# A change to a kernel

A Trainium2 kernel in Tile. Each change is traced through the code before it is run; then its result is given, and at the end why.

## The inputs

From the reference program:

~~~python
D_MODEL = 1024
BATCH = 1
SEQ = 256
DEPTH = 2
CTX_LEN = 256
GRID_W = 64
Q_BLOCK = 128
ROPE_THETA = 10000.0
NORM_EPS = 1e-6
HY_WIDTH = D_MODEL // 4
HY_SHORT = 3
HY_EMB = 33
HY_FILTER_HIDDEN = 64
HY_FAST_DECAY = 0.3
HY_SLOW_DECAY = 1.5
HY_DECAY_TARGET = 1e-2
DIFF_HEADS = 4
DIFF_WIDTH = D_MODEL // 4
DIFF_V_DIM = DIFF_WIDTH // DIFF_HEADS
DIFF_QK_DIM = DIFF_V_DIM // 2
GQA_HEAD_DIM = 64
GQA_WIDTH = D_MODEL // 2
GQA_HEADS = GQA_WIDTH // GQA_HEAD_DIM
GQA_KV_HEADS = GQA_HEADS // 4
GQA_REP = GQA_HEADS // GQA_KV_HEADS
MIX_WIDTH = HY_WIDTH + DIFF_WIDTH + GQA_WIDTH
OFF_DQ = 3 * HY_WIDTH
OFF_DK = OFF_DQ + 2 * DIFF_HEADS * DIFF_QK_DIM
OFF_DV = OFF_DK + 2 * DIFF_HEADS * DIFF_QK_DIM
OFF_GQ = OFF_DV + DIFF_WIDTH
OFF_GK = OFF_GQ + GQA_WIDTH
OFF_GV = OFF_GK + GQA_KV_HEADS * GQA_HEAD_DIM
IN_COLS = OFF_GV + GQA_KV_HEADS * GQA_HEAD_DIM
IN_SPLITS = [OFF_DQ, OFF_DK, OFF_DV, OFF_GQ, OFF_GK, OFF_GV]
D_FF = 256 * math.ceil(8 * D_MODEL / 3 / 256)
~~~

The reference program's inputs, by name, type and shape:

~~~text
x: float32 [1, 256, 1024]
c: float32 [1, 1024]
ctx: float32 [1, 256, 1024]
c_ctx: float32 [1024]
w_ada: float32 [2, 1024, 6144]
b_ada: float32 [2, 6144]
g_mix: float32 [2, 1024]
g_ffn: float32 [2, 1024]
w_in: float32 [2, 1024, 2304]
w_out: float32 [2, 1024, 1024]
hy_conv_w: float32 [2, 3, 768]
hy_conv_b: float32 [2, 768]
hy_w1: float32 [2, 33, 64]
hy_b1: float32 [2, 64]
hy_w2: float32 [2, 64, 64]
hy_b2: float32 [2, 64]
hy_w3: float32 [2, 64, 512]
hy_freq: float32 [2, 64]
hy_skip: float32 [2, 256]
diff_lq1: float32 [2, 32]
diff_lk1: float32 [2, 32]
diff_lq2: float32 [2, 32]
diff_lk2: float32 [2, 32]
diff_subln: float32 [2, 64]
gqa_qnorm: float32 [2, 64]
gqa_knorm: float32 [2, 64]
ffn_wg: float32 [1, 1024, 2816]
ffn_wu: float32 [1, 1024, 2816]
ffn_wd: float32 [1, 2816, 1024]
moe_router: float32 [1, 1024, 8]
moe_wg: float32 [1, 8, 1024, 3584]
moe_wu: float32 [1, 8, 1024, 3584]
moe_wd: float32 [1, 8, 3584, 1024]
g_final: float32 [1024]
~~~

## The kernel

This version passes the check below. Parts that the changes do not touch are left out, as marked.

~~~python
import math
from contextlib import ExitStack
import numpy as np
import concourse.bass as bass
import concourse.tile as tile
from concourse import mybir
from concourse._compat import with_exitstack
F32 = mybir.dt.float32
F32R = mybir.dt.float32r
I32 = mybir.dt.int32
AF = mybir.ActivationFunctionType
OP = mybir.AluOpType
AX = mybir.AxisListType
PSUM = bass.MemoryType.PSUM
D = 1024
KC = D // 128
SEQ = 256
DEPTH = 2
HY = 256
DFF = 2816
NE = 8
DFFE = 3584
EPS = 1e-6
DH, DQK, DV = 4, 32, 64
GH, GKV, GD = 8, 2, 64
OFF_DQ, OFF_DK, OFF_DV, OFF_GQ, OFF_GK = 768, 1024, 1280, 1536, 2048
R_CW, R_CB, R_SKIP, R_SUB, R_B1, R_B2, R_FREQ, R_GM, R_GF, R_BA = 0, 18, 24, 26, 27, 28, 29, 30, 38, 46
R_ALL = 94
MAGIC = 12582912.0
TWO_PI_HI = 6.28125
# ... lines 31 to 43 stand in the diff
    V, S, G, PE = nc.vector, nc.scalar, nc.gpsimd, nc.tensor
    def show(name, ap):
        if dbg is not None and name in dbg:
            nc.sync.dma_start(dbg[name], ap)
    def show4(name, aps):
        if dbg is not None and name in dbg:
            for t, ap in enumerate(aps):
                nc.sync.dma_start(dbg[name][:, t], ap)
    dr = ctx.enter_context(tc.tile_pool(name="spill", bufs=1, space=bass.MemoryType.DRAM))
    kq = ctx.enter_context(tc.tile_pool(name="keep", bufs=1))
    pa = ExitStack()
    kp = pa.enter_context(tc.tile_pool(name="consts", bufs=1))
    psum = pa.enter_context(tc.tile_pool(name="psum", bufs=2, space=PSUM))
    def bank(group, dt=F32):
        return psum.tile([128, 512], dt, name="ps" + group, tag=group, bufs=4 if group == "a" else 2)
    def run(g):
        for _ in g:
            pass
    def merge(*streams):
        done = [0] * len(streams)
        while True:
            left = [(done[j] / n, j) for j, (_, n) in enumerate(streams) if done[j] < n]
            if not left:
                break
            j = min(left)[1]
            next(streams[j][0], None)
            done[j] += 1
        for g, _ in streams:
# ... lines 72 to 75 left out
    def fr(ap):
        return ap.bitcast(F32)
# ... lines 78 to 84 left out
    identr = kq.tile([128, 128], F32R, name="identr")
    V.tensor_copy(identr, kc1[:, 0:128])
    nhalf = kq.tile([128, 16], F32, name="nhalf")
    V.memset(nhalf, -0.5)
    cst = kp.tile([128, KC, 32], F32, name="cst")
    V.memset(cst, 0.0)
    rT, gn, lam = [], [], []
    for i in range(DEPTH):
        rT.append(kp.tile([128, 128], F32, name=f"rT{i}"))
        ps = bank("t")
        PE.transpose(ps[:, 0:128], rows[:, i], ident)
# ... lines 96 to 100 left out
    def head_params():
        nc.sync.dma_start(vecs, I["p_vecs"].rearrange("(o l) c -> o l c", o=1).to_broadcast([128, 2, 256]))
        nc.sync.dma_start(rope, I["k_rope"].rearrange("(t p) c -> p t c", p=128))
        for i in range(DEPTH):
            V.tensor_scalar(vecs[:, i, 0:64], vecs[:, i, 0:64], -GD ** -0.5, None, op0=OP.mult)
            gn.append(vecs[:, i, 0:128].rearrange("p (a d) -> p a d", a=2))
            lam.append(kp.tile([128, 1], F32, name=f"lam{i}"))
# ... lines 108 to 116 left out
    def filters():
        with tc.tile_pool(name="flt", bufs=1) as fp:
# ... lines 119 to 132 left out
            for j in range(4):
# ... lines 134 to 136 left out
                S.activation(t[:, 0], raw, AF.Copy)
                G.tensor_sub(t[:, 1], raw, fr(t[:, 0]))
                dft.append(t)
                yield
            a = feat
            for w, r in ((w1.rearrange("k l n -> k (l n)"), R_B1), (w2, R_B2)):
                ps = bank("s")
                PE.matmul(ps[:, 0:256], w, a, start=True, stop=True)
                y = fp.tile([128, 256], F32, name="y", tag="hh")
                k = fp.tile([128, 256], F32, name="k", tag="hl")
# ... lines 147 to 149 left out
                G.tensor_scalar(k, k, MAGIC, None, op0=OP.subtract)
# ... lines 151 to 156 left out
            for i in range(DEPTH):
                o = slice(64 * i, 64 * i + 64)
                hd = []
                for t in range(2):
                    ps = bank("s")
                    PE.matmul(ps, a[o, 128 * t:128 * t + 128], w3[o], start=True, stop=True)
                    hd.append(fp.tile([128, 512], F32, name="hd", tag="hd", bufs=2))
                    V.tensor_mul(hd[t], ps, dec[:, t])
                    yield
                Hf[i] = dr.tile([128, 2, 2, 256], F32, name=f"hf{i}")
                for j in range(2):
# ... lines 168 to 173 left out
                    hh = fp.tile([128, 2, 256], F32R, name="hh", tag="hh")
                    hl = fp.tile([128, 2, 256], F32R, name="hl", tag="hl")
# ... lines 176 to 189 left out
    wp = pa.enter_context(tc.tile_pool(name="w", bufs=2))
    wk = pa.enter_context(tc.tile_pool(name="wk", bufs=2))
    up = pa.enter_context(tc.tile_pool(name="up", bufs=1))
# ... lines 193 to 196 left out
    def wload(src, a, b, raw=None):
        raw = wraw(src, a, b) if raw is None else raw
        hi = wp.tile([128, a, b], F32R, name="whi", tag="whi")
        lo = wp.tile([128, a, b], F32R, name="wlo", tag="wlo")
# ... lines 201 to 203 left out
    def rows_k(w, c0, n, k0=0, k1=KC):
        return w[128 * k0:128 * k1, c0:c0 + n].rearrange("(k p) n -> p k n", p=128)
    def mm3(ps, l, r, first, last):
        PE.matmul(ps, l[0], r[0], start=first, stop=False)
        PE.matmul(ps, l[0], r[1], start=False, stop=False)
        PE.matmul(ps, l[1], r[0], start=False, stop=last)
    held, ada_tag = {}, ["t"]
# ... lines 211 to 225 left out
    def ada_cols(i, v, r=None, *pool, hbs=(0, 1)):
        yield from ada_part(i, v, *pool, hbs=hbs)
        adp = held.pop((i, v)) if 1 in hbs else held[i, v]
        ps = bank("t")
        k0, k1 = 4 * hbs[0], 4 * hbs[-1] + 4
# ... lines 231 to 252 left out
    def ada_sum(i, v, n, then, *args):
        acc = [wk.tile([128, D], F32, name="acc", tag="aTl" if s else "aTh") for s in range(n)]
        for k in range(KC):
            for hb in range(2):
                sl = slice(512 * hb, 512 * hb + 512)
                raw = wk.tile([128, 512], F32, name="raw", tag="t2k", bufs=4)
                c0 = D * v + 512 * hb
# ... lines 260 to 269 left out
    def sum_cols(i, v, acc, ones, r=None):
        n = len(acc)
        ps = bank("t")
# ... lines 273 to 293 left out
    def load_x(s):
        xs = [wk.tile([128, D], F32, name="xn", tag="aTl" if s else "aTh") for _ in range(2)]
# ... lines 296 to 298 left out
    def normed(H, s, xs=None):
        ss = wk.tile([128, 2, 2], F32, name="ss", tag="ss", bufs=2)
        rs = wk.tile([128, 2], F32, name="rs", tag="rs", bufs=2)
        if xs is None:
            srcs = H[2 * s:2 * s + 2]
            xs = [wk.tile([128, D], F32, name="xn", tag="aTl" if s else "aTh") for _ in range(2)]
        else:
            srcs = xs
        for hb in range(2):
            for t in range(2):
                sq = wk.tile([128, 512], F32, name="sq", tag="e", bufs=5)
# ... lines 310 to 317 left out
        ps = bank("ts"[k2 % 2])
# ... lines 319 to 333 left out
        for s, xs in enumerate(xss):
            for k2 in range(KC // 2):
                modulate(s, turn_x(xs, k2), k2, col_a, col_b, uh, ul)
    def xblock(u, w, c0, n, tiles, take, pst=None, done=0):
# ... lines 338 to 340 left out
        for k0 in range(done, KC, kc):
            hi, lo = wload(rows_k(w, c0, n, k0, k0 + kc), kc, n)
# ... lines 343 to 365 left out
    def evac(dst, src):
        evac_n[0] += 1
        if evac_n[0] % 2:
            S.activation(dst, src, AF.Copy)
        else:
            V.tensor_copy(dst, src)
# ... lines 372 to 383 left out
        ps = bank("t")
        for c in range(nk):
            PE.transpose(ps[:, 128 * c:128 * c + 128], a[:, 128 * c:128 * c + 128], ident)
        at = half_of("aTh")
# ... lines 388 to 403 left out
    def mixer(i, u, streams, pools, begun, first, extra):
# ... lines 405 to 408 left out
        def take_dqk(t, ps):
# ... lines 410 to 424 left out
            for g in range(0 if isq else 2, 4):
# ... lines 426 to 428 left out
                dst = (qT if g < 2 else kT)[:, 4 * (g % 2):4 * (g % 2) + 4, 128 * t:128 * t + 128]
# ... lines 430 to 497 left out
        def head_norm(src, nh, t, j):
            sq = wk.tile([128, nh, GD], F32, name="hsq", tag="t2k", bufs=4)
            ss = wk.tile([128, nh], F32, name="hss", tag=f"hss{j}", bufs=2)
# ... lines 501 to 512 left out
        def take_gq(g):
            def take(t, ps):
                r = head_norm(ps[:, 0:256].rearrange("p (h d) -> p h d", d=GD), 4, t, 0)
                st = wk.tile([128, 4, 2, GD], F32R, name="gst", tag="e", bufs=5)
                S.activation(st[:, :, 0], r, AF.Copy)
                V.tensor_sub(st[:, :, 1], r, fr(st[:, :, 0]))
                sf = st.rearrange("p h a d -> p h (a d)")
                ps = bank("t", F32R)
                for m in range(4):
                    PE.transpose(ps[:, 128 * m:128 * m + 128], sf[:, m], identr)
                evac(qg[0][:, 4 * g:4 * g + 4, 128 * t:128 * t + 128], fr(ps).rearrange("p (m q) -> p m q", q=128))
# ... lines 524 to 552 left out
        def hy_blocks():
            for grp in (2, 1, 0):
                pst = [bank("a") for _ in range(2)]
                for k0 in (0, 4):
                    hi, lo = wload(rows_k(w, 256 * grp, 256, k0, k0 + 4), 4, 256)
# ... lines 558 to 577 left out
        qg.append(ap_.tile([128, GH, ntok], F32R, name="qg", tag="X1"))
# ... lines 579 to 649 left out
                    t = [wk.tile([128, streams, 256], F32, name="pt", tag="t2k", bufs=4) for _ in range(2)]
# ... lines 651 to 674 left out
        def diff_norm():
            on = wk.tile([128, 4, 256], F32, name="on", tag="st", bufs=1)
            for t in range(nq):
                p3 = od[:, t].rearrange("p (h d) -> p h d", d=64)
                sq = wk.tile([128, DH, 64], F32, name="dsq", tag="t2k", bufs=4)
                ss = wk.tile([128, DH], F32, name="dss", tag="dss", bufs=2)
# ... lines 681 to 702 left out
    def project(y, w, nq, gate, H):
        for hb in range(2):
            pst = [bank("a") for _ in range(nq)]
            order = (4, 6, 2, 0)
            for k0 in order:
                hi, lo = wload(rows_k(w, 512 * hb, 512, k0, k0 + 2), 2, 512)
# ... lines 709 to 722 left out
    def dense_ffn(u, gate, H, ap_):
        FT = DFF // 128
        half = FT // 2
        for fh in range(2):
            hh = ap_.tile([128, half, 512], F32R, name="hh", tag="hh")
            hl = ap_.tile([128, half, 512], F32R, name="hl", tag="hl")
            for f0 in range(0, half, 2):
                nf = min(2, half - f0)
                c0 = 128 * (fh * half + f0)
                kc = 1024 // (128 * nf)
                pst = [(bank("a"), bank("a")) for _ in range(nf)]
                for k0 in range(0, KC, kc):
                    ws = [wload(rows_k(I[n][0], c0, 128 * nf, k0, k0 + kc), kc, 128 * nf)
                          for n in ("ffn_wg", "ffn_wu")]
                    for j in range(nf):
                        cs = slice(128 * j, 128 * j + 128)
                        for ps, w in zip(pst[j], ws):
                            for k in range(kc):
                                mm3(ps, (w[0][:, k, cs], w[1][:, k, cs]), (u[0][:, k0 + k], u[1][:, k0 + k]),
                                    k0 + k == 0, k0 + k == KC - 1)
                        yield
                for j in range(nf):
                    pg, pu = pst[j]
                    sg = wk.tile([128, 512], F32, name="sg", tag="t2k", bufs=4)
                    S.activation(sg, pg, AF.Silu)
                    V.tensor_mul(sg, sg, pu)
                    S.activation(hh[:, f0 + j], sg, AF.Copy)
                    V.tensor_sub(hl[:, f0 + j], sg, fr(hh[:, f0 + j]))
            for hb in range(2):
                pst = [bank(g) for g in "stst"]
                for f0 in range(0, half, 2):
                    nf = min(2, half - f0)
                    r0 = 128 * (fh * half + f0)
                    hi, lo = wload(I["ffn_wd"][0][r0:r0 + 128 * nf, 512 * hb:512 * hb + 512]
                                   .rearrange("(k p) n -> p k n", p=128), nf, 512)
                    for t in range(4):
                        tk = slice(128 * t, 128 * t + 128)
                        for j in range(nf):
                            mm3(pst[t], (hh[:, f0 + j, tk], hl[:, f0 + j, tk]), (hi[:, j], lo[:, j]),
                                f0 + j == 0, f0 + j == half - 1)
                    yield
                for t in range(4):
                    residual(pst[t], t, hb, gate[t // 2], H)
    def new_u():
        uh = up.tile([128, KC, 512], F32R, name="uh", tag="uh")
        ul = up.tile([128, KC, 512], F32R, name="ul", tag="ul")
        return uh, ul
    def gates(i, v, n, pool):
        gts = [pool.tile([128, D], F32, name="gt", tag=f"gt{s}") for s in range(n)]
# ... lines 772 to 774 left out
    def begin():
        pst = {t: bank("a") for t in range(4)}
        def products(ts, ws):
            for t in ts:
                tk = slice(128 * t, 128 * t + 128)
                for k in range(4):
                    hi, lo = [x[:, k % 2] for x in ws[k // 2]]
                    mm3(pst[t], (u[0][:, k, tk], u[1][:, k, tk]), (hi, lo), k == 0, False)
        ET = mybir.EngineType
        with tc.tile_pool(name="start", bufs=1) as stp, tc.manual_schedule(
                engines={ET.PE, ET.Activation, ET.DVE, ET.SP}):
# ... lines 786 to 795 left out
            raws = [wraw(rows_k(I["w_in"][0], OFF_DQ, 512, k0, k0 + 2), 2, 512) for k0 in (0, 2)]
# ... lines 797 to 812 left out
    H = hp = None
    for i in range(DEPTH):
        last = i == DEPTH - 1
        n = 1 if last else 2
        u = new_u()
        if H is None:
            begun = begin()
        else:
            norm_T(cols[i, 1], cols[i, 0], *u, [normed(H, s) for s in range(2)])
        show(f"u{i}", fr(u[0]))
        with ExitStack() as mx:
            def pools(name):
                return mx.enter_context(tc.tile_pool(name=f"{name}{i}", bufs=1))
            y = mixer(i, u, n, pools, begun if i == 0 else None, ((filters(), 18),) if i == 0 else (),
                      () if last else ((ada_cols(i, 3), AP + 1),
                                       (chain(ada_cols(i, 4, R_GF), ada_part(i, 2)), 2 * AP + 1)))
        if H is None:
            hp = ctx.enter_context(tc.tile_pool(name="res", bufs=1, side="right"))
            H = []
            for j, nm in enumerate(("x", "ctx")):
                h = hp.tile([128, 2, D], F32, name="H", tag=f"H{j}")
                S.dma_start(h, I[nm].rearrange("o (t p) d -> p (o t) d", p=128))
                H += [h[:, 0], h[:, 1]]
        with tc.tile_pool(name=f"prj{i}", bufs=1) as gp:
            gt = [held.pop((i, 2))] if last else gates(i, 2, n, gp)
            run(project(y, I["w_out"][i], 2 * n, gt, H))
        show4(f"h{i}", H)
        if not last:
            u = new_u()
            norm_T(cols[i, 4], cols[i, 3], *u, [normed(H, s) for s in range(2)])
            with tc.tile_pool(name="ffn", bufs=1) as fp:
                gt = [fp.tile([128, D], F32, name="gt", tag=f"gt{s}") for s in range(n)]
                for v in (2, 5):
                    held[i + 1, v] = wk.tile([128, D], F32, name="adp", tag="adp", bufs=2)
                ones = fp.tile([128, 128], F32, name="ones")
                G.memset(ones, 1.0)
                merge((dense_ffn(u, gt, H, fp), 2 * (21 + 12)),
                      (chain(ada_sum(i, 5, 2, sum_rows, ones, gt),
                             ada_sum(i + 1, 0, 2, sum_cols, ones), ada_sum(i + 1, 1, 2, sum_cols, ones, R_GM),
                             ada_sum(i + 1, 3, 1, sum_cols, ones), ada_sum(i + 1, 4, 1, sum_cols, ones, R_GF),
                             ada_sum(i + 1, 2, 1, sum_rows, ones, [held[i + 1, 2]]),
                             ada_sum(i + 1, 5, 1, sum_rows, ones, [held[i + 1, 5]])), 7 * (2 * KC + 1)))
            show4("hffn", H)
    i = DEPTH - 1
# ... lines 857 to 862 stand in the diff
    gtf = mr.tile([128, D], F32, name="gtf")
    with tc.tile_pool(name="route", bufs=1) as rp:
        krow = rp.tile([128, 392], F32, name="krow")
        S.dma_start(krow, I["k_row"].to_broadcast([128, 392]))
        jlt = krow[:, 0:64].rearrange("p (e j) -> p e j", j=8)
        rr = krow[:, 64:128].rearrange("p (r e) -> p r e", e=8)
        ee = krow[:, 128:192].rearrange("p (r e) -> p r e", e=8)
        capr = krow[:, 192:200]
        slot = krow[:, 200:392]
        ones = rp.tile([128, 128], F32, name="ones")
# ... lines 873 to 875 left out
        rw = rp.tile([128, KC, NE], F32, name="rw")
        S.dma_start(rw, I["moe_router"][0].rearrange("(k p) e -> p k e", p=128))
        rws = rp.tile([128, KC, 2, NE], F32R, name="rws")
        V.tensor_copy(rws[:, :, 0], rw)
        V.tensor_sub(rws[:, :, 1], rw, fr(rws[:, :, 0]))
        ps = bank("t")
        for k in range(KC):
            for a in range(2):
                PE.matmul(ps[0:16, 0:256], rws[:, k].rearrange("p a e -> p (a e)"), u[a][:, k, 0:256],
                          start=(k == 0 and a == 0), stop=(k == KC - 1 and a == 1))
        lt = rp.tile([16, 256], F32, name="lt")
        V.tensor_copy(lt, ps[0:16, 0:256])
        ps = bank("t")
        for t in range(2):
            PE.transpose(ps[:, 16 * t:16 * t + 16], lt[:, 128 * t:128 * t + 128], ident[0:16, 0:16])
        lp = rp.tile([128, 2, 2, NE], F32, name="lp")
        V.tensor_copy(lp.rearrange("p t a e -> p (t a e)"), ps[:, 0:32])
        lg = rp.tile([128, 2, NE], F32, name="lg")
        V.tensor_add(lg, lp[:, :, 0], lp[:, :, 1])
        S.activation(gtf, held.pop((i, 5)), AF.Copy)
        utok = [mr.tile([128, 2, D], F32R, name="utok", tag="hA", bufs=2), hp.tile([128, 2, D], F32R, name="utok", tag="H1")]
        for a in range(2):
            for t in range(2):
                for kh in range(2):
                    ps = bank("s", F32R)
                    for k in range(4):
                        PE.transpose(ps[:, 128 * k:128 * k + 128], u[a][:, 4 * kh + k, 128 * t:128 * t + 128], identr)
                    S.activation(utok[a][:, t, 512 * kh:512 * kh + 512], fr(ps), AF.Copy)
        def place(val, n, name):
            sh = [128, n, NE, NE]
            a = val[:, :, None, :].to_broadcast(sh)
            b = val[:, :, :, None].to_broadcast(sh)
            gt1 = rp.tile(sh, F32, name=name + "_gt")
            eq1 = rp.tile(sh, F32, name=name + "_eq")
            pl = rp.tile([128, n, NE], F32, name=name + "_pl")
            V.tensor_tensor(gt1, a, b, op=OP.is_gt)
            V.tensor_tensor(eq1, a, b, op=OP.is_equal)
            V.tensor_mul(eq1, eq1, jlt[:, None].to_broadcast(sh))
# ... lines 914 to 916 left out
        mask = rp.tile([128, 2, NE], F32, name="mask")
        V.tensor_scalar(mask, place(lg, 2, "l"), 2.0, None, op0=OP.is_lt)
        lm = rp.tile([128, 2], F32, name="lm")
        V.reduce_max(lm, lg, axis=AX.X)
        ge = rp.tile([128, 2, NE], F32, name="ge")
        V.tensor_sub(ge, lg, lm[:, :, None].to_broadcast([128, 2, NE]))
# ... lines 923 to 925 left out
        V.reduce_sum(gs, ge, axis=AX.X)
        V.reciprocal(gs, gs)
        gates_e = mr.tile([128, 2, NE], F32, name="gates_e")
        V.tensor_mul(gates_e, ge, gs[:, :, None].to_broadcast([128, 2, NE]))
        pc = bank("t")
        PE.matmul(pc[:, 0:8], ones, mask[:, 0], start=True, stop=False)
        PE.matmul(pc[:, 0:8], ones, mask[:, 1], start=False, stop=True)
        PE.matmul(pc[:, 8:16], tri, mask[:, 0], start=True, stop=True)
        PE.matmul(pc[:, 16:24], ones, mask[:, 0], start=True, stop=False)
        PE.matmul(pc[:, 16:24], tri, mask[:, 1], start=False, stop=True)
        cnt = rp.tile([128, 1, NE], F32, name="cnt")
        V.tensor_copy(cnt[:, 0], pc[:, 0:8])
        pos = rp.tile([128, 2, NE], F32, name="pos")
        V.scalar_tensor_tensor(pos, mask, -1000.0, pc[:, 8:24].rearrange("p (t e) -> p t e", e=8), op0=OP.mult,
                               op1=OP.add)
        perm = rp.tile([128, NE, NE], F32, name="perm")
        V.tensor_tensor(perm, place(cnt, 1, "c")[:, 0, None, :].to_broadcast([128, NE, NE]), rr, op=OP.is_equal)
        def permuted(val, n, dst):
            sh = [128, n, NE, NE]
            tmp = rp.tile(sh, F32, name="ptmp", bufs=2)
            V.tensor_mul(tmp, val[:, :, None, :].to_broadcast(sh), perm[:, None].to_broadcast(sh))
            V.reduce_sum(dst, tmp, axis=AX.X)
        cs = rp.tile([128, 1, NE], F32, name="cs")
        permuted(cnt, 1, cs)
        ov = rp.tile([128, NE], F32, name="ov")
        V.tensor_tensor(ov, cs[:, 0], capr, op=OP.is_gt)
        ctl = rp.tile([128, 9], F32, name="ctl")
        V.reduce_sum(ctl[:, 8:9], ov, axis=AX.X)
        et = rp.tile([128, NE, NE], F32, name="et")
        V.tensor_mul(et, perm, ee)
        V.reduce_sum(ctl[:, 0:8], et, axis=AX.X)
        ctli = mr.tile([128, 9], I32, name="ctli")
        V.tensor_copy(ctli, ctl)
        posr = rp.tile([128, 2, NE], F32, name="posr")
# ... lines 960 to 966 stand in the diff
                V.tensor_scalar(pick[:, t, c0:c0 + w], slot[:, b:b + w], posr[:, t, r:r + 1], None, op0=OP.is_equal)
    show("um", fr(utok[0]))
    show("gates", gates_e)
    pa.close()
    ids = {}
    def ex(r):
        if r not in ids:
            v = nc.values_load(ctli[0:1, r:r + 1], engines=[mybir.EngineType.SP], min_val=0, max_val=NE - 1)
            ids[r] = bass.ds(v, 1)
        return ids[r]
    pm = ctx.enter_context(ExitStack())
    rawp = pm.enter_context(tc.tile_pool(name="raws", bufs=RAW))
# ... lines 979 to 993 stand in the diff
    def mload(src, a, b):
        return split_w(load_raw(src, a, b), a, b)
    def wblock(w, e, r0, nr, c0, ncol):
        src = w[0][e, r0:r0 + nr, c0:c0 + ncol]
        return src.rearrange("o (k p) n -> p (o k) n", p=128)
# ... lines 999 to 1007 stand in the diff
    def drive(rounds):
        flat = [(n, s) for n, rnd in enumerate(rounds) for s in rnd]
        raws, tiles, ahead = {}, {}, [0, 0]
        def load(upto):
            while ahead[0] < min(upto, len(flat)):
                raws[ahead[0]] = load_raw(flat[ahead[0]][1][1](), *flat[ahead[0]][1][2])
                ahead[0] += 1
        def split(rnd):
            while ahead[1] < len(flat) and flat[ahead[1]][0] <= rnd:
                s = flat[ahead[1]][1]
                load(ahead[1] + 1)
                raw = raws.pop(ahead[1])
                tiles[ahead[1]] = (raw,) + (split_w(raw, *s[2]) if s[3] else ())
                ahead[1] += 1
        load(RAW)
        first_tokens()
        split(0)
        n = 0
        with tc.manual_schedule(engines={mybir.EngineType.PE}):
            for r, rnd in enumerate(rounds):
                split(r + 1)
                for i, s in enumerate(rnd):
                    if s[3]:
                        s[3](tiles[n + i])
                for i, s in enumerate(rnd):
                    if s[4]:
                        s[4](tiles[n + i])
                    tiles.pop(n + i)
                n += len(rnd)
                load(n + RAW)
                for fn, args in due.pop(now[0], []):
                    fn(*args)
                now[0] += 1
                if r == len(rounds) - 3:
                    fin.append(Final())
            while due:
# ... lines 1044 to 1102 stand in the diff
                        cs = slice(512 * h, 512 * h + 512)
# ... lines 1104 to 1129 stand in the diff
            if j == 0:
# ... lines 1131 to 1161 stand in the diff
                    src = hB[r, fb][:, c:c + 2]
                    S.activation(s[:, 0], src, AF.Copy)
# ... lines 1164 to 1222 stand in the diff
        g = gates_r[:, t, r:r + 1]
        if not fin:
            V.scalar_tensor_tensor(sl, o, g, sl, op0=OP.mult, op1=OP.add)
        else:
            with tc.issue_after(newest[0].ins):
# ... lines 1228 to 1244 stand in the diff
                V.tensor_add(o, o, part)
            S.activation(self.sq, o, AF.Square, accum_out=self.ss[:, t, hb:hb + 1])
            (V if hb else G).tensor_mul(o, o, self.gf[:, 512 * hb:512 * hb + 512])
            if hb == 1:
                o, ss = self.o[t], self.ss[:, t]
                V.tensor_add(ss[:, 2:3], ss[:, 0:1], ss[:, 1:2])
                V.tensor_scalar(ss[:, 2:3], ss[:, 2:3], 1.0 / D, EPS, op0=OP.mult, op1=OP.add)
                G.tensor_tensor(ss[:, 2:3], ss[:, 2:3], nhalf[:, 0:1], op=OP.pow)
                if t == 0:
                    V.tensor_scalar(o, o, ss[:, 2:3], None, op0=OP.mult)
                else:
# ... lines 1256 to 1271 stand in the diff
                nc.sync.dma_start(raw, ud[a][:, 4 * kh:4 * kh + 4])
# ... lines 1273 to 1283 stand in the diff
                        wt = mload(wblock(w, es, 512 * kh, 512, 256 * fb, 256), 4, 256)
                        for j in range(2):
                            cs_ = slice(128 * j, 128 * j + 128)
                            for k in range(4):
                                kk = 4 * kh + k
                                mm3(ps[j], (wt[0][:, k, cs_], wt[1][:, k, cs_]), (uT[0][:, kk], uT[1][:, kk]),
                                    kk == 0, kk == KC - 1)
                    for j in range(2):
                        sj = sg[:, 256 * j:256 * j + 256]
                        if a == 0:
                            S.activation(sj, ps[j], AF.Silu)
                        else:
                            V.tensor_mul(sj, sj, ps[j])
                            S.activation(hh[:, j], sj, AF.Copy)
                            V.tensor_sub(hl[:, j], sj, fr(hh[:, j]))
                for j in range(2):
                    wd = mload(wblock(WD, es, 256 * fb + 128 * j, 128, 0, D), 1, D)
                    for t in range(2):
                        tk = slice(128 * t, 128 * t + 128)
                        for hb in range(2):
                            hs = slice(512 * hb, 512 * hb + 512)
                            mm3(d[t][hb], (hh[:, j, tk], hl[:, j, tk]), (wd[0][:, 0, hs], wd[1][:, 0, hs]),
                                fb == 0 and j == 0, fb == DFFE // 256 - 1 and j == 1)
            for t in range(2):
                for hb in range(2):
                    sl = acc[0][:, t, 512 * hb:512 * hb + 512]
# ... lines 1310 to 1314 left out
def constants():
# ... lines 1316 to 1326 left out
    for hd in (DQK, GD):
        m = hd // 4
# ... lines 1329 to 1346 left out
    e, j = np.meshgrid(np.arange(NE), np.arange(NE), indexing="ij")
    k["k_row"] = np.concatenate([(j < e).ravel(), e.ravel(), j.ravel(), CAPS,
# ... lines 1349 to 1351 left out
def packed(a):
    rows = np.zeros((DEPTH, 128, 128), np.float32)
    for r, n in ((R_CW, "hy_conv_w"), (R_CB, "hy_conv_b"), (R_SKIP, "hy_skip"), (R_GM, "g_mix"), (R_GF, "g_ffn"),
                 (R_BA, "b_ada")):
        v = np.asarray(a[n]).reshape(DEPTH, -1, 128)
        rows[:, r:r + v.shape[1]] = v
# ... lines 1358 to 1367 left out
def kernel(**inputs):
# ... lines 1369 to 1371 left out
    arrays, I = {}, {}
# ... lines 1373 to 1375 left out
    for n, a in data.items():
        arrays[f"in_{n}_dram"] = a
        I[n] = nc.dram_tensor(f"in_{n}_dram", a.shape, mybir.dt.from_np(a.dtype), kind="ExternalInput").ap()
    out = nc.dram_tensor("out_0_dram", (1, SEQ, D), F32, kind="ExternalOutput").ap()
# ... lines 1380 to 1383 left out
~~~

## The check

Each version is built for the chip and then run in the instruction-level simulator with its race detector on. The run must end, and the outputs must be finite and agree with the reference within bounds. A version can fail by a data race, a semaphore race, a deadlock, NaN or inf, wrong values, a read of memory that it has not written, or a refusal by the build. The simulator fills memory that was never written with NaN and refuses most reads of bytes that still belong to an earlier tile. Tile gives a tile its slot at its first write; tiles of one tag take their slots in the order in which the code first writes them, while other ready work may be reordered; a deadlock over slots is found when the kernel is built. The race detector takes semaphore waits and drains, with what follows from them, as order. Queue order serves between TensorE's matmuls and transposes, except in the row-tile case below; on another engine it does not order a compute instruction's write after an earlier compute instruction's read, whatever the distance. It also counts as data races, when nothing orders them, two engines on one PSUM bank and 32-partition quadrant, reads included; two matmuls from different row tiles of one tiling mode into one bank and quadrant; and two Pool instructions in which different Q7 cores both read or both write the same 16 partitions, the cores being counted from each operand's start partition. A wait on an engine's compute instruction covers its earlier compute instructions. Most reads of SBUF or PSUM bytes last written under another tensor's name are refused, padding included.

## Change 1, to the kernel above

~~~diff
--- before.py
+++ after.py
@@ -31,13 +31,13 @@
 TWO_PI_MID = float(np.float32(2 * math.pi - 6.28125))
 TWO_PI_LO = float(np.float32(2 * math.pi - 6.28125 - np.float64(np.float32(2 * math.pi - 6.28125))))
 PI_SAFE = 3.1415925
-CAPS = [192, 160, 128, 128, 64, 64, 64, 32]
-COLS = [(0, 0, 0, "B"), (128, 1, 0, "B"), (256, 2, 0, "B"), (384, 3, 0, "B"), (512, 0, 128, "A"), (576, 4, 0, "A"),
-        (640, 5, 0, "A"), (704, 6, 0, "A"), (768, 1, 128, "C"), (800, 7, 0, "C")]
+CAPS = [192, 160, 96, 96, 64, 64, 64, 32]
+COLS = [(0, 0, 0, "B"), (128, 1, 0, "B"), (256, 0, 128, "A"), (320, 4, 0, "A"), (384, 5, 0, "A"), (448, 6, 0, "A"),
+        (512, 1, 128, "C"), (544, 2, 0, "C"), (576, 2, 32, "C"), (608, 2, 64, "C"), (640, 3, 0, "C"), (672, 3, 32, "C"),
+        (704, 3, 64, "C"), (736, 7, 0, "C")]
 WIDE = {"B": 128, "A": 64, "C": 32}
-RAW = 11
+RAW = 14
 UPS = [(0, 1024), (1024, 1024), (2048, 1024), (3072, 512)]
-COST = {"B": 1.39, "A": 0.87, "C": 0.44}
 @with_exitstack
 def trunk(ctx: ExitStack, tc: tile.TileContext, I, out, dbg=None):
     nc = tc.nc
@@ -857,6 +857,9 @@
     u = new_u()
     norm_T(cols[i, 4], cols[i, 3], *u, [normed(H, 0)])
     ud = [dr.tile([128, KC, 256], F32, name=f"ud{a}") for a in range(2)]
+    hd = dr.tile([128, 2, D], F32, name="hd")
+    for t in range(2):
+        S.dma_start(hd[:, t], H[t])
     for a in range(2):
         S.dma_start(ud[a], fr(u[a][:, :, 0:256]))
     mr = ctx.enter_context(tc.tile_pool(name="moer", bufs=1, side="right"))
@@ -960,7 +963,7 @@
         permuted(pos, 2, posr)
         gates_r = mr.tile([128, 2, NE], F32, name="gates_r")
         permuted(gates_e, 2, gates_r)
-        pick = mr.tile([128, 2, 832], F32R, name="pick")
+        pick = mr.tile([128, 2, 768], F32R, name="pick")
         for c0, r, b, kind in COLS:
             w = WIDE[kind]
             for t in range(2):
@@ -979,15 +982,15 @@
     mp = pm.enter_context(tc.tile_pool(name="moe", bufs=1))
     mps = pm.enter_context(tc.tile_pool(name="mps", bufs=4, space=PSUM))
     def mbank(tag, dt=F32):
-        return mps.tile([128, 512], dt, name="m" + tag, tag=tag, bufs={"b": 5, "a": 2, "q": 1}[tag])
+        return mps.tile([128, 512], dt, name="m" + tag, tag=tag, bufs={"b": 3, "a": 3, "q": 2}[tag])
     def load_raw(src, a, b):
         raw = rawp.tile([128, a, b], F32, name="raw", tag="raw")
         nc.sync.dma_start(raw, src)
         return raw
     newest = [None]
     def split_w(raw, a, b):
-        hi = mp.tile([128, a, b], F32R, name="whi", tag="whi", bufs=4)
-        lo = mp.tile([128, a, b], F32R, name="wlo", tag="wlo", bufs=4)
+        hi = mp.tile([128, a, b], F32R, name="whi", tag="whi", bufs=3)
+        lo = mp.tile([128, a, b], F32R, name="wlo", tag="wlo", bufs=3)
         S.activation(hi, raw, AF.Copy)
         newest[0] = V.tensor_sub(lo, raw, fr(hi))
         return hi, lo
@@ -999,9 +1002,14 @@
     WG, WU, WD = I["moe_wg"], I["moe_wu"], I["moe_wd"]
     NF = DFFE // 128
     xs, acc = {}, []
-    colof = {(kind, r): c0 for c0, r, _, kind in COLS}
-    parts = {r: [k for k in "BAC" if (k, r) in colof] for r in range(NE)}
-    hB, hA, half = {}, {}, {}
+    units = {r: [] for r in range(NE)}
+    for c0, r, _, kind in COLS:
+        u = units[r]
+        if kind == "C" and u and u[-1][0] == "C" and len(u[-1]) == 2:
+            u[-1] += (c0,)
+        else:
+            u.append((kind, c0))
+    hB, hF, half = {}, {}, {}
     now, due = [0], {}
     def after(n, fn, *args):
         due.setdefault(now[0] + n, []).append((fn, args))
@@ -1044,59 +1052,59 @@
                 now[0] = min(due)
                 for fn, args in due.pop(now[0]):
                     fn(*args)
-    def beside(main, others):
-        mean = (sum(s[0] for s in main) + sum(s[0] for s in others)) / (len(main) + len(others))
-        out, owed, j = [], 0.0, 0
-        for n in range(0, len(main), 2):
-            rnd = main[n:n + 2]
-            owed += sum(s[0] - mean for s in rnd)
-            left = len(main) - 60 - n
-            while j < len(others) and (owed >= 0 or len(others) - j > 2 * left):
-                owed -= mean - others[j][0]
-                rnd.append(others[j])
-                j += 1
-            out.append(rnd)
+    def beside(main, others, tail):
+        out, j, n = [], 0, len(main) // 2
+        for i in range(n):
+            upto = (i + 1) * (len(others) - tail) // n
+            out.append(main[2 * i:2 * i + 2] + others[j:upto])
+            j = upto
+        while j < len(others):
+            out.append(others[j:j + 4])
+            j += 4
         return out
-    def gather(tiles):
-        c0 = colof[tiles[0]]
-        whole = tiles[0][0] != "B"
-        n = sum(WIDE[t[0]] for t in tiles)
-        for t in tiles:
-            w = WIDE[t[0]]
-            xs[t] = mp.tile([128, KC, w], F32, name="xA", tag="x" + t[0], bufs={"A": 4, "C": 2}[t[0]]) if whole else mp.tile(
-                [128, KC, 2, w], F32R, name="xB", tag="xB", bufs=4)
+    def weave(*streams):
+        out, done = [], [0] * len(streams)
+        total = [sum(map(len, g)) * (1 if i else 0.8) for i, g in enumerate(streams)]
+        while any(streams):
+            j = min((done[j] / total[j], j) for j in range(len(streams)) if streams[j])[1]
+            g = streams[j].pop(0)
+            done[j] += len(g)
+            out += g
+        return out
+    def gather(c0, n, dst):
         for k in range(KC):
             ps = mbank("b")
             for a in range(2):
-                o = ps[:, 0:n] if whole else ps[:, n * a:n * a + n]
+                o = ps[:, n * a:n * a + n] if len(dst) > 1 else ps[:, 0:n]
                 for t in range(2):
                     PE.matmul(o, utok[a][:, t, 128 * k:128 * k + 128], pick[:, t, c0:c0 + n],
-                              start=(t == 0 and not (whole and a)), stop=(t == 1 and not (whole and not a)))
-            for t in tiles:
-                w, j = WIDE[t[0]], colof[t] - c0
-                if whole:
-                    evac(xs[t][:, k], ps[:, j:j + w])
-                else:
-                    evac(xs[t][:, k], ps.rearrange("p (a s) -> p a s", a=2)[:, :, j:j + w])
-    def mm_few(o, n, x, w, first, last):
-        s = x.shape[1]
-        for h in range(128 // s):
-            PE.matmul(o[s * h:s * h + s, 0:n], x, w[:, n * h:n * h + n], start=first, stop=last,
-                      tile_position=(0, s * h), skip_group_check=True)
+                              start=(t == 0 and (len(dst) > 1 or a == 0)), stop=(t == 1 and (len(dst) > 1 or a == 1)))
+            if len(dst) > 1:
+                for j, x in enumerate(dst):
+                    evac(x[:, k], ps.rearrange("p (a s) -> p a s", a=2)[:, :, 128 * j:128 * j + 128])
+            else:
+                evac(dst[0][:, k], ps[:, 0:n])
+    def mm_few(o, n, xs_, w, first, last):
+        for j, x in enumerate(xs_):
+            s = x.shape[1]
+            for h in range(128 // s):
+                PE.matmul(o[s * h:s * h + s, n * j:n * j + n], x, w[:, n * h:n * h + n], start=first, stop=last,
+                          tile_position=(0, s * h), skip_group_check=True)
     def products(r, dense, few, load, shape):
-        fns = [fn if any(k in parts[r] for k in ks) else None for fn, ks in ((dense, "B"), (few, "AC"))]
-        return sum(COST[k] for k in parts[r]), load, shape, *fns
+        fns = [fn if any((u[0] == "B") == (fn is dense) for u in units[r]) else None for fn in (dense, few)]
+        return r, load, shape, *fns
     def up(r, fb):
         bk = {}
         c0, width = UPS[fb]
         kn = 1024 // width
-        ring = "b" if "B" in parts[r] else "a"
+        ring = "b" if units[r][0][0] == "B" else "a"
         def step(j, k0):
             first, last = k0 == 0, k0 + kn == KC
             def dense(wt):
+                u = units[r][0]
                 if first:
-                    bk["B"] = [mbank(ring) for _ in range(width // 512)]
-                x, o = xs["B", r], bk["B"]
+                    bk[u] = [mbank(ring) for _ in range(width // 512)]
+                x, o = xs[u], bk[u]
                 for i in range(kn):
                     k = k0 + i
                     for h, oh in enumerate(o):
@@ -1104,26 +1112,27 @@
                         mm3(oh, (x[:, k, 0], x[:, k, 1]), (wt[1][:, i, cs], wt[2][:, i, cs]), first and i == 0,
                             last and i == kn - 1)
                 if last:
-                    after(0, activate, "B", r, fb, j, o)
+                    activate(u, r, fb, j, o)
             def few(wt):
-                kind = parts[r][-1]
-                if first:
-                    bk[kind] = [mbank(ring)]
-                x, o = xs[kind, r], bk[kind]
-                for i in range(kn):
-                    mm_few(o[0], width * WIDE[kind] // 128, x[:, k0 + i], wt[0][:, i], first and i == 0,
-                           last and i == kn - 1)
-                if last:
-                    after(0, activate, kind, r, fb, j, o)
+                for u in units[r]:
+                    if u[0] != "B":
+                        if first:
+                            bk[u] = [mbank(ring)]
+                        for i in range(kn):
+                            mm_few(bk[u][0], width * WIDE[u[0]] // 128, [x[:, k0 + i] for x in xs[u]], wt[0][:, i],
+                                   first and i == 0, last and i == kn - 1)
+                        if last:
+                            activate(u, r, fb, j, bk[u])
             return products(r, dense, few, lambda: wblock((WG, WU)[j], ex(r), 128 * k0, 128 * kn, c0, width),
                             (kn, width))
-        return [step(j, k0) for j in range(2) for k0 in range(0, KC, kn)]
-    def activate(kind, r, fb, j, o):
-        w = UPS[fb][1] * WIDE[kind] // 128
+        return [[step(j, k0) for j in range(2) for k0 in range(0, KC, kn)]]
+    def activate(u, r, fb, j, o):
+        w = UPS[fb][1] * WIDE[u[0]] // 128 * (len(u) - 1)
         if j == 0:
-            half[kind, r] = mp.tile([128, 1024], F32, name="sgB", tag="big", bufs=3) if kind == "B" else mp.tile(
-                [128, 512], F32, name="sgA", tag="sgA", bufs=2)
-        sg = half[kind, r]
+            n = 8 * WIDE[u[0]] * (len(u) - 1)
+            half[u] = mp.tile([128, n], F32, name="sg", tag={1024: "big", 512: "sgA", 256: "sgC"}[n],
+                              bufs=2 if n == 1024 else 3)
+        sg = half[u]
         for h, oh in enumerate(o):
             n = min(512, w - 512 * h)
             s = sg[:, 512 * h:512 * h + n]
@@ -1131,31 +1140,36 @@
                 S.activation(s, oh[:, 0:n], AF.Silu)
             else:
                 V.tensor_mul(s, s, oh[:, 0:n])
-                after(1 + h, turn, kind, r, fb, h, s)
-    def turn(kind, r, fb, h, s):
+                after(1 + h, turn, u, r, fb, h, s)
+    def turn(u, r, fb, h, s):
         q = mbank("q")
         n = s.shape[1] // 128
         for c in range(n):
             PE.transpose(q[:, 128 * c:128 * c + 128], s[:, 128 * c:128 * c + 128], ident)
-        f0, g = UPS[fb][0] // 128, 128 // WIDE[kind]
-        q4 = q[:, 0:128 * n].rearrange("p (c s) -> p c s", s=128)
-        if kind == "B":
-            if h == 0:
-                hB[r, fb] = mp.tile([128, 8, 128], F32, name="hB", tag="hB", bufs=4)
-            evac(hB[r, fb][:, 4 * h:4 * h + n], q4)
-        else:
-            if fb == 0:
-                hA[r] = mr.tile([128, NF, WIDE[kind]], F32, name="hA", tag="hA", bufs=2)
-            evac(hA[r][:, f0:f0 + g * n].rearrange("p (a c) s -> p c a s", a=g),
-                 q4.rearrange("p c (a s) -> p c a s", a=g))
+        w, m = WIDE[u[0]], len(u) - 1
+        f0, g, n = UPS[fb][0] // 128, 128 // w, n // m
+        for j in range(m):
+            q4 = q[:, 128 * n * j:128 * n * j + 128 * n].rearrange("p (c s) -> p c s", s=128)
+            if u[0] == "B":
+                if h == 0:
+                    hB[r, fb] = mp.tile([128, UPS[fb][1] // 128, 128], F32, name="hB", tag="hB" if fb < 3 else "hB3",
+                                        bufs=3 if fb < 3 else 1)
+                evac(hB[r, fb][:, 4 * h:4 * h + n], q4)
+            else:
+                if fb == 0 and j == 0:
+                    hF[u] = mr.tile([128, NF, m, w], F32, name="hF", tag="hA" if m * w == 64 else "hC",
+                                    bufs=2 if m * w == 64 else 3)
+                evac(hF[u][:, f0:f0 + g * n, j].rearrange("p (a c) s -> p c a s", a=g),
+                     q4.rearrange("p c (a s) -> p c a s", a=g))
     def down(r):
         o, cut = {}, {}
-        ring = "b" if "B" in parts[r] else "a"
+        ring = "b" if units[r][0][0] == "B" else "a"
         def step(f):
             first, last = f == 0, f == NF - 1
             def dense(wt):
+                u = units[r][0]
                 if first:
-                    o["B"] = [mbank(ring) for _ in range(2)]
+                    o[u] = [mbank(ring) for _ in range(2)]
                 fb, c = divmod(f, 8)
                 if f % 2 == 0:
                     s = mp.tile([128, 2, 2, 128], F32R, name="stB", tag="stB", bufs=2)
@@ -1164,59 +1178,69 @@
                     V.tensor_sub(s[:, 1], src, fr(s[:, 0]))
                     cut[0] = s
                 s = cut[0]
-                for h, oh in enumerate(o["B"]):
+                for h, oh in enumerate(o[u]):
                     cs = slice(512 * h, 512 * h + 512)
                     mm3(oh, (s[:, 0, f % 2], s[:, 1, f % 2]), (wt[1][:, 0, cs], wt[2][:, 0, cs]), first, last)
-                if last and parts[r] == ["B"]:
-                    after(0, finish, r, o)
+                if last:
+                    take(u, o[u])
             def few(wt):
-                kind = parts[r][-1]
-                if first:
-                    o[kind] = [mbank(ring)]
-                mm_few(o[kind][0], 8 * WIDE[kind], hA[r][:, f], wt[0][:, 0], first, last)
+                for u in units[r]:
+                    if u[0] != "B":
+                        if first:
+                            o[u] = [mbank(ring)]
+                        mm_few(o[u][0], 8 * WIDE[u[0]], [hF[u][:, f, j] for j in range(len(u) - 1)], wt[0][:, 0],
+                               first, last)
+                        if last:
+                            take(u, o[u])
                 if last:
-                    after(0, finish, r, o)
+                    after(0, finish, r)
             return products(r, dense, few, lambda: wblock(WD, ex(r), 128 * f, 128, 0, D), (1, D))
-        return [step(f) for f in range(NF)]
-    def finish(r, o):
-        ys, pt = {}, {}
-        for kind in parts[r]:
-            ys[kind] = []
-            for ob in o[kind]:
-                n = min(512, 8 * WIDE[kind])
-                y = mp.tile([128, 2, 512], F32R, name="y" + kind, tag="big", bufs=3)[:, :, 0:n]
-                S.activation(y[:, 0], ob[:, 0:n], AF.Copy)
-                V.tensor_sub(y[:, 1], ob[:, 0:n], fr(y[:, 0]))
-                ys[kind].append(y)
-            c0, w = colof[kind, r], WIDE[kind]
-            if kind == "B":
-                pds = [pick[:, t, c0:c0 + 128] for t in range(2)]
-            else:
-                g = 128 // w
-                pd = mp.tile([128, 2, g, w], F32R, name="pd", tag="pt")
-                G.tensor_copy(pd, fr(pick[:, :, None, c0:c0 + w]).to_broadcast([128, 2, g, w]))
-                pds = [pd[:, t].rearrange("p a s -> p (a s)") for t in range(2)]
-            q = mbank("q", F32R)
-            for t in range(2):
-                PE.transpose(q[:, 128 * t:128 * t + 128], pds[t], identr)
-            p = mp.tile([128, 2, 128], F32R, name="pt" + kind, tag="pt" + kind)
-            evac(p, fr(q[:, 0:256]).rearrange("p (t s) -> p t s", s=128))
-            pt[kind] = p
-        n = 256 if "C" in parts[r] else 512
+        return [[step(f) for f in range(NF)]]
+    ys = {}
+    def take(u, o):
+        ys[u] = []
+        n = min(512, 8 * WIDE[u[0]] * (len(u) - 1))
+        for ob in o:
+            tag = "big" if u[0] == "B" else "yA" if n == 512 else "yC"
+            y = mp.tile([128, 2, n], F32R, name="y" + u[0], tag=tag, bufs=1 if tag == "yA" else 2)
+            S.activation(y[:, 0], ob[:, 0:n], AF.Copy)
+            V.tensor_sub(y[:, 1], ob[:, 0:n], fr(y[:, 0]))
+            ys[u].append(y)
+    def finish(r):
+        pt = {}
+        for u in units[r]:
+            w = WIDE[u[0]]
+            for j, c0 in enumerate(u[1:]):
+                if u[0] == "B":
+                    pds = [pick[:, t, c0:c0 + 128] for t in range(2)]
+                else:
+                    g = 128 // w
+                    pd = mp.tile([128, 2, g, w], F32R, name="pd", tag="pt")
+                    G.tensor_copy(pd, fr(pick[:, :, None, c0:c0 + w]).to_broadcast([128, 2, g, w]))
+                    pds = [pd[:, t].rearrange("p a s -> p (a s)") for t in range(2)]
+                q = mbank("q", F32R)
+                for t in range(2):
+                    PE.transpose(q[:, 128 * t:128 * t + 128], pds[t], identr)
+                p = mp.tile([128, 2, 128], F32R, name="pt" + u[0], tag="ptF", bufs=6)
+                evac(p, fr(q[:, 0:256]).rearrange("p (t s) -> p t s", s=128))
+                pt[u, j] = p
+        n = 256 if any(u[0] == "C" for u in units[r]) else 512
         for j, (c0, t) in enumerate((c0, t) for c0 in range(0, D, n) for t in range(2)):
-            after(1 + j, scatter, r, t, c0, n, ys, pt)
+            after(1 + j * n // 512, scatter, r, t, c0, n, pt)
     fin = []
-    def scatter(r, t, c0, n, ys, pt):
+    def scatter(r, t, c0, n, pt):
         o = mbank("q")[:, 0:n]
         ops = []
-        for kind in parts[r]:
-            w = WIDE[kind]
-            for a in range(2):
-                if kind == "B":
-                    ops.append((pt[kind][:, t], ys[kind][c0 // 512][:, a, c0 % 512:c0 % 512 + n]))
-                else:
-                    q, i = divmod(c0, 8 * w)
-                    ops.append((pt[kind][w * q:w * q + w, t], ys[kind][0][w * q:w * q + w, a, i:i + n]))
+        for u in units[r]:
+            w = WIDE[u[0]]
+            for j in range(len(u) - 1):
+                for a in range(2):
+                    if u[0] == "B":
+                        ops.append((pt[u, j][:, t], ys[u][c0 // 512][:, a, c0 % 512:c0 % 512 + n]))
+                    else:
+                        q, i = divmod(c0, 8 * w)
+                        i += 8 * w * j
+                        ops.append((pt[u, j][w * q:w * q + w, t], ys[u][0][w * q:w * q + w, a, i:i + n]))
         for j, (l, m) in enumerate(ops):
             PE.matmul(o, l, m, start=(j == 0), stop=(j == len(ops) - 1))
         sl = acc[0][:, t, c0:c0 + n]
@@ -1228,17 +1252,21 @@
                 V.scalar_tensor_tensor(sl, o, g, gtf[:, c0:c0 + n], op0=OP.mult, op1=OP.mult)
                 fin[0].add(t, c0 // 512, sl)
     def whole(r):
-        return [s for fb in range(len(UPS)) for s in up(r, fb)] + down(r)
+        return [g for fb in range(len(UPS)) for g in up(r, fb)] + down(r)
+    def flat(groups):
+        return [s for g in groups for s in g]
     class Final:
         def __init__(self):
-            self.gf = mp.tile([128, D], F32, name="gf", tag="xB", bufs=4)
+            self.gf = mp.tile([128, D], F32, name="gf", tag="xB")
             nc.sync.dma_start(self.gf, I["g_final"].rearrange("(o d) -> o d", o=1).to_broadcast([128, D]))
-            self.o = [mp.tile([128, D], F32, name="fo", tag="xB", bufs=4) for _ in range(2)]
-            self.sq = mp.tile([128, 512], F32, name="fsq", tag="sgA", bufs=2)
-            self.ss = mp.tile([128, 2, 3], F32, name="fss", tag="pt")
+            fo = hp.tile([128, 2, D], F32, name="fo", tag="H0")
+            nc.sync.dma_start(fo, hd)
+            self.o = [fo[:, t] for t in range(2)]
+            self.sq = mp.tile([128, 512], F32, name="fsq", tag="sgA", bufs=3)
+            self.ss = mp.tile([128, 2, 3], F32, name="fss", tag="fss")
             for t in range(2):
-                G.tensor_mul(self.o[t], acc[0][:, t], gtf)
-                G.tensor_add(self.o[t], self.o[t], H[t])
+                G.tensor_mul(acc[0][:, t], acc[0][:, t], gtf)
+                G.tensor_add(self.o[t], self.o[t], acc[0][:, t])
         def add(self, t, hb, part=None):
             o = self.o[t][:, 512 * hb:512 * hb + 512]
             if part is not None:
@@ -1256,16 +1284,23 @@
                     S.activation(o, o, AF.Copy, scale=ss[:, 2:3])
                 nc.sync.dma_start(out[0, 128 * t:128 * t + 128], o)
     def first_tokens():
-        gather([("B", 0), ("B", 1)])
-        gather([k for k in colof if k[0] != "B"])
-        gather([("B", 2), ("B", 3)])
+        xB = [mp.tile([128, KC, 2, 128], F32R, name="xB", tag="xB"),
+              hp.tile([128, KC, 2, 128], F32R, name="xB", tag="H0")]
+        gather(0, 256, xB)
+        xF = mp.tile([128, KC, 512], F32, name="xF", tag="xF")
+        gather(256, 512, [xF])
+        for r in range(NE):
+            for u in units[r]:
+                w = WIDE[u[0]]
+                xs[u] = xB[u[1] // 128] if u[0] == "B" else [xF[:, :, c0 - 256:c0 - 256 + w] for c0 in u[1:]]
         acc.append(hp.tile([128, 2, D], F32, name="acc", tag="H1"))
         G.memset(acc[0], 0.0)
-    drive(beside([s for r in range(4) for s in whole(r)], [s for r in range(4, 8) for s in whole(r)]))
+    drive(beside(flat(whole(1) + whole(0)), weave(whole(7), whole(2) + whole(3)) + flat(whole(4) + whole(5) + whole(6)),
+                 8))
     flag = nc.values_load(ctli[0:1, 8:9], min_val=0, max_val=NE)
     with tc.If(flag > 0):
         G.memset(acc[0], 0.0)
-        uT = [mp.tile([128, KC, 256], F32R, name=f"uT{a}", tag="xB", bufs=4) for a in range(2)]
+        uT = [mp.tile([128, KC, 256], F32R, name=f"uT{a}", tag=("xB", "xF")[a]) for a in range(2)]
         for a in range(2):
             for kh in range(2):
                 raw = rawp.tile([128, 4, 256], F32, name="raw", tag="raw")
@@ -1273,11 +1308,11 @@
                 S.activation(uT[a][:, 4 * kh:4 * kh + 4], raw, AF.Copy)
         for e in range(NE):
             es = slice(e, e + 1)
-            d = [[mbank("b") for _ in range(2)] for _ in range(2)]
+            d = [[mbank("b"), mbank("ba"[t])] for t in range(2)]
             for fb in range(DFFE // 256):
-                hh = mp.tile([128, 2, 256], F32R, name="hh", tag="big", bufs=3)
-                hl = mp.tile([128, 2, 256], F32R, name="hl", tag="big", bufs=3)
-                sg = mp.tile([128, 512], F32, name="sgf", tag="sgA", bufs=2)
+                hh = mp.tile([128, 2, 256], F32R, name="hh", tag="big", bufs=2)
+                hl = mp.tile([128, 2, 256], F32R, name="hl", tag="big", bufs=2)
+                sg = mp.tile([128, 512], F32, name="sgf", tag="sgA", bufs=3)
                 for a, w in enumerate((WG, WU)):
                     ps = [mbank("a")[:, 0:256] for _ in range(2)]
                     for kh in range(2):
~~~

### Trace

1. The hunks in order.
   - Tables: `CAPS`, `COLS` (14 columns, 768 slots), `RAW` 14, `COST` gone.
   - `hd`: a DRAM copy of `H[0]`, `H[1]`. `pick` is 768 wide.
   - PSUM rings: b 3, a 3, q 2. `whi`/`wlo` have 3 slots.
   - `units[r]` replaces `parts`; C columns are paired.
   - `weave` is new, `beside` and `gather` are rewritten; `mm_few` takes a list.
   - `up`/`activate`/`turn`: tags `big` 2, `sgA` 3, `sgC` 3, `hB` 3, `hB3` 1, `hA` 2, `hC` 3.
   - `down`/`take`/`finish`/`scatter`: y tiles in `big`, `yA` (1 slot) or `yC` (2), `ptF` 6.
   - `Final`: `fo` in H0 from `hd`, `gf` in `xB`, `fss`.
   - `first_tokens`: one `xB` in `mp`, one in H0, one `xF`. `drive(beside(...,8))`.
   - Fallback: `uT` in `xB` and `xF`, d banks from b and a.

2. Units. Rank 0: `("B",0)`, `("A",256)`. Rank 1: `("B",128)`, `("C",512)`. Rank 2: `("C",544,576)`, then `len(u[-1]) == 2` is false, so `("C",608)`. Rank 3 likewise. Ranks 4, 5, 6: one A each. Rank 7: `("C",736)`. The last column ends at 736+32 = 768, the width of `pick`.

3. PSUM. The rings sum to 3+3+2 = 8 banks. Ranks 0 and 1 take two dense banks and one few bank from b, exactly 3, and `activate` or `take` reads them at the last step. The other ranks take at most two from a. The fallback holds `mbank("b")` three times and one a, leaving two a banks for `ps`. The counts fit.

4. Space, per partition. `mp`: 8192 `xB` + 16384 `xF` + 8192 `big` + 6144 `sgA` + 3072 `sgC` + 12288 `hB` + 2048 `hB3` + 24576 `whi`/`wlo` + 4096 `stB` + 4096 `yA` + 4096 `yC` + 1024 `pt` + 6144 `ptF` + 32 `fss` = 100384. `raws` 57344. `mr`: `hA` slots sized by `utok`, 16384; `hC` 10752; `pick` 6144; `gtf` 4096; small tiles about 200. `hp` 16384. `identr` and `nhalf` 576. The sum is near 212260, and the limit is about 208 KiB. The tiles of the omitted lines (where `ident` lives) cannot be counted, so the fit is close but not shown to fail.

5. H0 and `hd`. Does anyone read `H[0]` after `xB` takes H0? `S.dma_start(hd[:, t], H[t])` is traced before, and `Final` now reads `hd`. Both tiles are 8192 bytes. Rank 1 runs first in `whole(1) + whole(0)`, so H0's `xB` is done long before `fo`. `gf` takes the other `xB` slot after rank 0's ups. This closes.

6. Rounds. `up` gives 16 steps for each of fb 0 to 2 (2 × 8) and 8 for fb 3 (2 × 4), so 56; `down` gives 28. A rank has 84 steps. `main` has 168, so n = 84. `others` has 504. In round i, `upto = (i + 1) * 496 // 84`: round 0 ends at 5, round 41 at 248, round 83 at 496. The last 8 go out as two rounds of 4. There are 86 rounds, 0 to 85.

7. The middle. Rank 1 ends at round 41. `after(1 + j * n // 512, ...)` with n = 256 puts its eight scatters at 42 to 45. The two `big` y tiles are needed again by rank 0's first `sg`, at main step 91, round 45; the first y is last read at 43. `yC`: the woven ranks 7 and 3 end 28 steps apart, about rounds 37 and 42, with rank 1 at 41. The one ending at 37 makes its last scatter at 41, before the third allocation at 42. Two slots suffice.

8. `sgA`: at fb 3 the j = 0 activation may fall in the same round as fb 2's j = 1, before its `turn`. Three slots cover that. `hA`: rank 3 is done near 42, rank 4 starts there and rank 0 gets its tile near 50, so two are live. `hC`: ranks 7, 1 and one of 2 or 3 make three. These close.

9. The end of `main`. Rank 0's f = 27 is in round 83. `take(("A",256), ...)` has n = min(512, 8·64·1) = 512, so its tag is `yA`, `bufs=1`. `after(0, finish, r)` runs in `due.pop(83)`. n = 512 there, so scatters come at 84 (0, t 0), 85 (0, t 1), 86 (512, t 0) and 87 (512, t 1). Each reads `ys[u][0][w * q:w * q + w, a, i:i + n]`, q = 0 or 1, for the A unit. The slot is held until the matmul of 87.

10. Rank 6 is last in `others`; its f = 27 is step 503, in round 85. `take(("A",448), ...)` again has n = 512 and tag `yA`. `S.activation(y[:, 0], ...)` is the first write of the second tile and needs rank 0's slot. `finish(6)` runs at 85 and its first scatter is due at 86.

11. Can TensorE reach the matmul of 87 first? The loop and `while due` both stand inside `tc.manual_schedule(engines={mybir.EngineType.PE})`, so TensorE keeps code order. At 86 come rank 0's third scatter, then rank 6's first. The latter reads `ys[("A",448)]`, not written until the slot is free; the slot is freed by rank 0's fourth scatter at 87, which stands behind it on TensorE. That is a cycle: scatter 6/0 → y of rank 6 → release of rank 0's y → scatter 0/3 → TensorE order → scatter 6/0. No other engine's progress breaks it.

12. Was an earlier `yA` reuse of this kind? Rank 3 ends at 42 or before, rank 4 at step 335 (about round 56), rank 5 at 419 (about 71), rank 0 at 83. All gaps exceed four rounds. Only 83 against 85 is too short.

13. A second fault at the same place. `len(rounds) - 3` = 83, so `fin.append(Final())` comes right after round 83's `finish`. Rank 0's four scatters at 84 to 87 then meet a non-empty `fin` and call `fin[0].add`, which squares, multiplies by `gf` and normalises at hb = 1. Rank 6's four do the same again. The norm and `gf` would be applied twice, giving wrong values if it ever ran.

14. Weighing. The slot cycle on `yA` holds under every schedule that keeps TensorE's order, and the build finds it before any value exists. The doubled `add` ranks second. The space sum is tight but points to no refusal on the printed lines. The forecast is a deadlock over the single `yA` slot.

Verdict before the run: it deadlocks (chance of passing: 3 in 100).

### Result

The version deadlocked.

~~~text
DeadlockException: Deadlock detected!
Tile yA_16263 (needed by I-16264, InstActivation from kernel.py::1206) is waiting for a slot of tag 'yA' (without tag= or offset=, a tile's tag is its name) of pool 'moe' (bufs=1); all of that tag's slots are held by yA_16197.
If the tiles on a line above must be live at the same time, raise bufs= for their tag or give some of them another tag.
  line 1415, in kernel: with tile.TileContext(nc) as tc:
~~~

## Trying a fix

Steps 9 to 11 found it: `yA_16197` is rank 0's tile, `yA_16263` rank 6's, and `I-16264` its first activation. Step 13's early `Final` shares the cause, the tail of 8. A tail of 24 cures both. Separately, `mm_few` lets pair member j = 1's `start` clear j = 0's written-bits; only j = 0 may start.

~~~diff
--- before.py
+++ after.py
@@ -1089,5 +1089,5 @@
             s = x.shape[1]
             for h in range(128 // s):
-                PE.matmul(o[s * h:s * h + s, n * j:n * j + n], x, w[:, n * h:n * h + n], start=first, stop=last,
+                PE.matmul(o[s * h:s * h + s, n * j:n * j + n], x, w[:, n * h:n * h + n], start=first and j == 0, stop=last,
                           tile_position=(0, s * h), skip_group_check=True)
     def products(r, dense, few, load, shape):
@@ -1297,5 +1297,5 @@
         G.memset(acc[0], 0.0)
     drive(beside(flat(whole(1) + whole(0)), weave(whole(7), whole(2) + whole(3)) + flat(whole(4) + whole(5) + whole(6)),
-                 8))
+                 24))
     flag = nc.values_load(ctli[0:1, 8:9], min_val=0, max_val=NE)
     with tc.If(flag > 0):
~~~

Rank 6 ends in round 89, after rank 0's last scatter at 87; `Final` follows that scatter in round 87. Woven ranks end at 39 and 44, rank 1 at 41, so two `yC` slots and six `ptF` slots still serve. No space is added. The pair's second member overwrites where the first one's start cleared the bits. The near-full space and left-out lines remain the risk, but a pass is likelier than not. Chance of passing: 72 in 100.

The patched version passed the check.

The run confirms that the two edits together pass; the patched version was not run on a chip. It tests neither hunk alone, so the `start` mend rests on its rule. The ranks given to `yA_16197` and `yA_16263` are by count, as the message names none. The patch cures the slot cycle and adds no wait. It gives up overlap: 24 of `others`' steps, instead of 8, now run after `main`.

## Why change 1 failed

Deciding rule, from the code and the message: a one-slot tile's last reader must not stand behind a reader of its successor on an engine kept in code order.

Before the change the y tiles shared the three slots of `big`, and `beside` hurried `others` so that they ended well before `main`.

A second rule, from the Trainium skill's page "PSUM — Partial Sum Buffer": `first_mm` clears the written-bits of the whole bank in each quadrant it writes. A column group begun earlier there then has its first product overwritten by its next matmul. The old `mm_few` took one `x` per bank.

On a chip. The build stops while the instructions are being ordered, so no program exists and nothing reaches a chip.

The trace in hindsight. The forecast was right. Step 11 decided it, with the rounds counted in steps 6, 9 and 10. The message confirms `yA`, its single slot and the waiting activation; it does not name the ranks. Step 4 rested partly on omitted lines. The patched version keeps every tile size and slot count and passed, so the space fits.

Step 13's doubled `add` is real by count (not run). In the patched version `Final()` comes in round 87, after rank 0's last scatter in code order.

Step 3 counted banks only and missed `start=first` for both column groups of a pair such as `("C",544,576)`. The resulting loss of the first group's first product was never run, since the build stopped first.

To carry over. When a change alters the round schedule or gives a tag fewer slots, tabulate for each tile the round of its first write and of its last reader on the engine kept in code order, the last rounds included. Check also that a closing stage keyed to the round count starts after the earlier groups' delayed work, and that no matmul sets `start` in a PSUM bank and quadrant where another group is still open.
